# A change to a kernel

A Trainium2 kernel in Tile. Each change is traced through the code before it is run; then its result is given, and at the end why.

## The inputs

From the reference program:

~~~python
D_MODEL = 1024
BATCH = 1
SEQ = 2048
DEPTH = 1
DEC_BATCH = 8
DEC_SEQ = 8
PAST_LEN = 16384
PAGE_SIZE = 128
D_MIX = 2 * D_MODEL
W_POOL = D_MIX // 2
W_LRU = D_MIX - W_POOL
POOL_WINDOWS = (2, 4, 8, 16)
N_POOL_GROUPS = 4
POOL_GROUP = W_POOL // N_POOL_GROUPS
POOL_BUF = 15
LRU_HEADS = 8
LRU_HEAD_DIM = W_LRU // LRU_HEADS
CONV_WIDTH = 4
CONV_BUF = CONV_WIDTH - 1
LRU_C = 8.0
NORM_EPS = 1e-6
D_IN = 2 * W_POOL + 2 * W_LRU
kernel_name = "hymba_pool_rglru_decoder_step"
_drawn_inputs = setup_inputs
def setup_inputs(seed: int = 0) -> dict:
    key = jax.random.key(seed)
    ks = jax.random.split(key, 20)
    f32 = jnp.float32
    a0 = jax.random.uniform(ks[15], (DEPTH, W_LRU), f32, 0.9, 0.999)
    a_base = a0 ** (1.0 / LRU_C)
    return {
        "x_prompt": jax.random.normal(ks[0], (BATCH, SEQ, D_MODEL), f32),
        "x_sample": jax.random.normal(ks[1], (DEC_BATCH, DEC_SEQ, D_MODEL), f32),
        "state_pool": jax.random.normal(ks[2], (DEPTH, DEC_BATCH, POOL_BUF, W_POOL), f32),
        "state_conv": jax.random.normal(ks[3], (DEPTH, DEC_BATCH, CONV_BUF, W_LRU), f32),
        "state_lru": 0.5 * jax.random.normal(ks[4], (DEPTH, DEC_BATCH, W_LRU), f32),
        "norm_pre": 1.0 + 0.1 * jax.random.normal(ks[5], (DEPTH, D_MODEL), f32),
        "norm_post": 1.0 + 0.1 * jax.random.normal(ks[6], (DEPTH, D_MODEL), f32),
        "w_in": jax.random.normal(ks[7], (DEPTH, D_MODEL, D_IN), f32) * D_MODEL ** -0.5,
        "pool_w": jax.random.normal(ks[8], (DEPTH, N_POOL_GROUPS, POOL_GROUP, POOL_GROUP), f32) * POOL_GROUP ** -0.5,
        "pool_scale": 1.0 + 0.1 * jax.random.normal(ks[9], (DEPTH, W_POOL), f32),
        "conv_w": jax.random.normal(ks[10], (DEPTH, CONV_WIDTH, W_LRU), f32) * CONV_WIDTH ** -0.5,
        "conv_b": 0.02 * jax.random.normal(ks[11], (DEPTH, W_LRU), f32),
        "lru_wa": jax.random.normal(ks[12], (DEPTH, LRU_HEADS, LRU_HEAD_DIM, LRU_HEAD_DIM), f32) * LRU_HEAD_DIM ** -0.5,
        "lru_ba": 0.02 * jax.random.normal(ks[13], (DEPTH, W_LRU), f32),
        "lru_wx": jax.random.normal(ks[14], (DEPTH, LRU_HEADS, LRU_HEAD_DIM, LRU_HEAD_DIM), f32) * LRU_HEAD_DIM ** -0.5,
        "lru_bx": 0.02 * jax.random.normal(ks[16], (DEPTH, W_LRU), f32),
        "lru_lam": jnp.log(a_base) - jnp.log1p(-a_base),
        "w_out": jax.random.normal(ks[17], (DEPTH, D_MIX, D_MODEL), f32) * D_MIX ** -0.5,
    }
def setup_inputs(seed=0):
    import zlib
    import numpy as np
    out = dict(_drawn_inputs(seed))
    spreads = {}
    factors = {'lru_ba': 8.0, 'lru_bx': 7.673}
    for name, (base, spread) in spreads.items():
        noise = np.random.default_rng([zlib.crc32(name.encode()), seed]).standard_normal(out[name].shape)
        drawn = base * np.exp(spread * noise) if base else spread * noise
        out[name] = __import__('jax').numpy.asarray(drawn.astype(out[name].dtype))
    for name, factor in factors.items():
        out[name] = (out[name] * factor).astype(out[name].dtype)
    return out
~~~

## The kernel

This version passes the check below. Parts that the changes do not touch are left out, as marked.

~~~python
import math
from contextlib import ExitStack
import numpy as np
import concourse.bass as bass
import concourse.tile as tile
from concourse import mybir
from concourse._compat import with_exitstack
F32 = mybir.dt.float32
F32R = mybir.dt.float32r
I32 = mybir.dt.int32
AF = mybir.ActivationFunctionType
ALU = mybir.AluOpType
P = 128
D = 1024
KT = D // P
T_P = 2048
N_S, S_S = 8, 8
T_ALL = T_P + N_S * S_S
CW = 426
CHUNKS = [(s, min(s + CW, T_ALL)) for s in range(0, T_ALL, CW)]
NCH = len(CHUNKS)
LAST = NCH - 1
XO = 16
XR = [(s - (XO if e == T_ALL else 0), e) for s, e in CHUNKS]
assert all(b - a <= CW for a, b in XR)
PW = T_P - CHUNKS[LAST][0]
PB = 15
CB = 3
SP_ST = PB + S_S
SC_ST = CB + S_S
W_LRU_LAST = PW + N_S * SC_ST
TW = max(PB + CW, W_LRU_LAST, 512)
EW = max(PB + CW, PB + PW + N_S * SP_ST, 512)
NG = 4
WINDOWS = (2, 4, 8, 16)
NH = 8
NBLK = 16
EPS = 1e-6
LOG2E = 1.4426950408889634
LN2_HI = 0.693359375
LN2_LO = -2.12194440e-4
ROUND = 12582912.0
PIECE = 512
C_SCALE, C_CW, C_CB, C_BA, C_BX, C_LAM, C_NP = 0, 8, 40, 48, 56, 64, 72
N_PAR = 80
WIN_LATE = (3,)
T3, T1, T2, T4 = range(4)
# ... lines 48 to 56 stand in the diff
    tc: tile.TileContext,
    xt: bass.AP,
    x: bass.AP,
    w_in: bass.AP,
    w_pt: bass.AP,
    pool_w: bass.AP,
    lru_w: bass.AP,
    w_out: bass.AP,
    par: bass.AP,
    norm_post: bass.AP,
    st_pool: bass.AP,
    st_conv: bass.AP,
    st_lru: bass.AP,
    y: bass.AP,
    o_pool: bass.AP,
    o_conv: bass.AP,
    o_lru: bass.AP,
):
    nc = tc.nc
    sb = ctx.enter_context(tc.tile_pool(name="sb", bufs=1))
    ps = ctx.enter_context(tc.tile_pool(name="ps", bufs=4, space=bass.MemoryType.PSUM))
    def t_tile(name, dtype=F32):
        return sb.tile([P, TW], dtype, tag="t", bufs=T_BUFS, name=name)
    def e_tile(name):
        return sb.tile([P, EW], F32, tag="e", bufs=E_BUFS, name=name)
    def raw_tile(name):
        return sb.tile([P, 512], F32, tag="raw", bufs=RAW_BUFS, name=name)
    def half_tile(name, dtype=F32R):
        return sb.tile([P, 2, 4 * P], dtype, tag="whl", bufs=8, name=name)
    def z_psum(name):
        return ps.tile([P, 512], F32, tag="z", bufs=4, name=name)
    def s_psum(name):
        return ps.tile([P, 512], F32, tag="s", bufs=4, name=name)
    def split(hi, lo, src, hi_eng, lo_eng):
        if hi_eng is nc.scalar:
            hi_eng.copy(out=hi, in_=src)
        else:
            hi_eng.tensor_copy(out=hi, in_=src)
        lo_eng.tensor_tensor(out=lo, in0=src, in1=hi.bitcast(F32), op=ALU.subtract)
    nc.scalar.preload_act_table_set("natural_log_exp_and_others")
    parT = sb.tile([P, N_PAR], F32, name="parT")
    def col(base, i):
        return parT[:, base + i:base + i + 1]
    ones = sb.tile([P, P], F32, name="ones")
    nc.vector.memset(ones, 1.0)
    epsT = sb.tile([P, 2], F32, name="epsT")
# ... lines 103 to 108 stand in the diff
    lam4 = sb.tile([P, NH], F32, name="lam4")
    def softplus4():
        lam = parT[:, C_LAM:C_LAM + NH]
        V = nc.vector
        s8 = sb.tile([P, 6, NH], F32, name="s8")
        n8 = sb.tile([P, NH], I32, name="n8")
        z, n, r, q, e, m = (s8[:, i, :] for i in range(6))
        V.tensor_scalar(out=m, in0=lam, scalar1=-1.0, scalar2=0.0, op0=ALU.mult, op1=ALU.max)
        V.scalar_tensor_tensor(out=z, in0=lam, scalar=-1.0, in1=lam, op0=ALU.mult, op1=ALU.max)
        V.tensor_scalar(out=n, in0=z, scalar1=LOG2E, scalar2=126.0, op0=ALU.mult, op1=ALU.min)
        V.tensor_scalar(out=n, in0=n, scalar1=ROUND, scalar2=-ROUND, op0=ALU.add, op1=ALU.add)
        V.scalar_tensor_tensor(out=r, in0=n, scalar=LN2_HI, in1=z, op0=ALU.mult, op1=ALU.subtract)
        V.scalar_tensor_tensor(out=r, in0=n, scalar=LN2_LO, in1=r, op0=ALU.mult, op1=ALU.add)
        V.tensor_scalar(out=r, in0=r, scalar1=-1.0, scalar2=None, op0=ALU.max)
        V.tensor_scalar(out=q, in0=r, scalar1=1.0 / math.factorial(8), scalar2=None, op0=ALU.mult)
        for i in range(7, 0, -1):
            V.scalar_tensor_tensor(out=q, in0=q, scalar=1.0 / math.factorial(i), in1=r, op0=ALU.add, op1=ALU.mult)
        V.tensor_scalar(out=n, in0=n, scalar1=-1.0, scalar2=127.0, op0=ALU.mult, op1=ALU.add)
        V.tensor_copy(out=n8, in_=n)
        V.tensor_scalar(out=n8, in0=n8, scalar1=23, scalar2=None, op0=ALU.logical_shift_left)
        V.scalar_tensor_tensor(out=e, in0=q, scalar=1.0, in1=n8.bitcast(F32), op0=ALU.add, op1=ALU.mult)
        V.tensor_scalar(out=q, in0=e, scalar1=2.0, scalar2=None, op0=ALU.add)
        V.reciprocal(out=q, in_=q)
        V.tensor_tensor(out=e, in0=e, in1=q, op=ALU.mult)
        V.tensor_tensor(out=r, in0=e, in1=e, op=ALU.mult)
        V.tensor_scalar(out=q, in0=r, scalar1=1.0 / 15, scalar2=None, op0=ALU.mult)
        for i in range(6, 0, -1):
            V.scalar_tensor_tensor(out=q, in0=q, scalar=1.0 / (2 * i + 1), in1=r, op0=ALU.add, op1=ALU.mult)
        V.scalar_tensor_tensor(out=q, in0=q, scalar=1.0, in1=e, op0=ALU.add, op1=ALU.mult)
        V.scalar_tensor_tensor(out=q, in0=q, scalar=2.0, in1=m, op0=ALU.mult, op1=ALU.add)
        V.tensor_scalar(out=lam4, in0=q, scalar1=4.0, scalar2=None, op0=ALU.mult)
    mixed = tc.dram_tile([P, NBLK, T_ALL], F32, name="mixed")
    def load_w(blk):
        t = []
        for h in range(2):
            r = raw_tile(f"wr{blk}_{h}")
            nc.sync.dma_start(out=r, in_=w_in[blk, :, 512 * h:512 * (h + 1)])
            t.append(half_tile(f"w{blk}_{h}"))
            split(t[h][:, 0, :], t[h][:, 1, :], r, nc.scalar, nc.gpsimd)
        return t
    def load_small(src, n, name):
        r = raw_tile(name + "r")
        nc.sync.dma_start(out=r[:, :n], in_=src)
        return split_small(r, n, name)
    def split_small(r, n, name):
        t = sb.tile([P, 2, 512], F32R, tag="sw", bufs=1, name=name)
        split(t[:, 0, :n], t[:, 1, :n], r[:, :n], nc.scalar, nc.gpsimd)
        return t
    wtd = tc.dram_tile([P, 4, KT, PIECE], F32, name="wtd")
    s2d = tc.dram_tile([P, N_PAIR, 2, PIECE], F32, name="s2d")
    def tp_tile(name):
        return sb.tile([P, 512], F32, tag="tp", bufs=4, name=name)
    def half_slot(name, dtype):
        return sb.tile([P, KT * CW], dtype, tag="xn", bufs=2 * NCH, name=name)
    xn = [None] * NCH
    xraw = [None] * NCH
    def load_x(c, k0, k1):
        lo, hi = XR[c]
        W = hi - lo
        if xraw[c] is None:
            xraw[c] = half_slot(f"xr{c}", F32)
        dst = xraw[c][:, k0 * W:k1 * W].rearrange("p (k t) -> p k t", t=W)
        return nc.sync.dma_start(out=dst, in_=xt[:, k0:k1, lo:hi])
    def x_part(c, k):
        lo, hi = XR[c]
        W = hi - lo
        if xraw[c] is not None:
            return xraw[c][:, k * W:(k + 1) * W]
# ... lines 177 to 197 stand in the diff
        los = []
        def lo():
            if los:
                p, src = los.pop(0)
                lo_part(c, p, src, lo_engs[p.start // W * len(lo_engs) // KT])
        for k in range(KT):
            src = x_part(c, k)
            last = nc.vector.scalar_tensor_tensor(
                out=src, in0=src, scalar=col(C_NP, k), in1=r, op0=ALU.mult, op1=ALU.mult)
            n = 1 if xraw[c] is None or (c == 1 and k < 2) else 2
            if n == 1 or k % 2:
                k0 = k + 1 - n
                if n == 2:
# ... lines 211 to 218 stand in the diff
        return last
    def lo_part(c, p, src, eng):
        eng.tensor_tensor(out=xn[c][1][:, p], in0=src, in1=xn[c][0][:, p].bitcast(F32), op=ALU.subtract)
    def w_k(w, k):
        if len(w) == 2:
            return (w[k // 4][:, i, (k % 4) * P:(k % 4 + 1) * P] for i in range(2))
        o = k % 2 * 256 + w[4] * P
        return (w[k // 2][:, i, o:o + P] for i in range(2))
    def z_k(out, w, c, k, ext=False):
        W = XR[c][1] - XR[c][0]
        o = 0 if ext or c < LAST else XO
        wh, wl = w_k(w, k)
        xh, xl = (xn[c][i][:, k * W + o:(k + 1) * W] for i in range(2))
        nc.tensor.matmul(out, lhsT=wh, rhs=xh, start=(k == 0), stop=False)
        nc.tensor.matmul(out, lhsT=wh, rhs=xl, start=False, stop=False)
        nc.tensor.matmul(out, lhsT=wl, rhs=xh, start=False, stop=(k == KT - 1))
    def z_matmul(w, c, name, ext=False):
        lo, hi = XR[c] if ext else CHUNKS[c]
        out = z_psum(name)[:, :hi - lo]
        for k in range(KT):
            z_k(out, w, c, k, ext)
        return out
    def mm3(out, terms):
        n = len(terms)
        for i, (wh, wl, ah, al) in enumerate(terms):
            nc.tensor.matmul(out, lhsT=wh, rhs=ah, start=(i == 0), stop=False)
            nc.tensor.matmul(out, lhsT=wh, rhs=al, start=False, stop=False)
            nc.tensor.matmul(out, lhsT=wl, rhs=ah, start=False, stop=(i == n - 1))
    def seq8(ap, base, stride, off, n):
        return ap[:, base:base + N_S * stride].rearrange("p (s t) -> p s t", t=stride)[:, :, off:off + n]
    def hist_tile(name):
        return sb.tile([P, 16], F32, tag="hist", bufs=4, name=name)
    def pool_evac(blk, j, c, Z, hist, rs):
        E = e_tile(f"e{blk}_{c}")
        W = CHUNKS[c][1] - CHUNKS[c][0]
# ... lines 254 to 257 left out
        if rs is not None:
            nc.vector.tensor_tensor(out=E[:, PB:PB + W], in0=Z, in1=rs, op=ALU.mult)
        elif c < LAST:
            nc.scalar.copy(out=E[:, PB:PB + W], in_=Z)
        else:
            if hist is None:
                nc.scalar.copy(out=E[:, 0:PB + PW], in_=Z[:, XO - PB:XO + PW])
                Z = Z[:, XO:]
            else:
                nc.scalar.copy(out=E[:, PB:PB + PW], in_=Z[:, :PW])
            nc.scalar.copy(
# ... lines 269 to 271 left out
            sp = sb.tile([P, N_S, PB], F32, tag="sp", bufs=2, name=f"sp{blk}")
# ... lines 273 to 275 left out
        if c < (LAST if blk < 2 else LAST - 1):
            nh = hist_tile(f"hp{blk}_{c}")
            nc.gpsimd.tensor_copy(out=nh[:, :PB], in_=E[:, CW:CW + PB])
        return E, nh
    def pool_window(blk, g, c, E):
        w = WINDOWS[g]
        L = PB + CW if c < LAST else PB + PW + N_S * SP_ST
        src, sh = E, 1
        cur = None
        while sh < w:
            dst = (t_tile if g == 0 and c < LAST else e_tile)(f"s{blk}_{c}_{sh}")
            last = 2 * sh == w
            first = PB if last else 2 * sh - 1
            nc.vector.tensor_tensor(
                out=dst[:, first:L], in0=src[:, first:L], in1=src[:, first - sh:L - sh], op=ALU.add
# ... lines 291 to 293 left out
        d = t_tile(f"d{blk}_{c}")
        W = CHUNKS[c][1] - CHUNKS[c][0]
        if c < LAST:
            nc.vector.scalar_tensor_tensor(
                out=d[:, :W], in0=S[:, PB:PB + W], scalar=1.0 / w, in1=E[:, PB:PB + W],
                op0=ALU.mult, op1=ALU.subtract)
        else:
# ... lines 301 to 303 left out
            nc.vector.scalar_tensor_tensor(
                out=d[:, PW:W].rearrange("p (s t) -> p s t", t=S_S),
                in0=seq8(S, PB + PW, SP_ST, PB, S_S), scalar=1.0 / w,
                in1=seq8(E, PB + PW, SP_ST, PB, S_S), op0=ALU.mult, op1=ALU.subtract)
            op = sb.tile([P, N_S + 1, PB], F32, tag="op", bufs=1, name=f"op{blk}")
# ... lines 309 to 311 left out
        if c == 0:
            f = t_tile(f"df{blk}")
            nc.vector.tensor_tensor(out=f[:, :w - 1], in0=S[:, PB:PB + w - 1], in1=rcnt[:, :w - 1], op=ALU.mult)
            nc.vector.tensor_tensor(out=d[:, :w - 1], in0=f[:, :w - 1], in1=E[:, PB:PB + w - 1], op=ALU.subtract)
        if g and c < LAST:
            return d[:, :W]
        dh = t_tile(f"dh{blk}_{c}", F32R)
        dl = t_tile(f"dl{blk}_{c}", F32R)
        split(dh[:, :W], dl[:, :W], d[:, :W], nc.scalar, nc.gpsimd)
        return dh[:, :W], dl[:, :W]
    stores = []
    def pool_mm(g, c, ds, sgs, pw):
        Ys = []
        for j in range(2):
            Y = s_psum(f"y{2 * g + j}_{c}")[:, :CHUNKS[c][1] - CHUNKS[c][0]]
# ... lines 327 to 329 left out
            Ys.append(Y)
        return Ys
    def pool_out(g, c, sgs, Ys):
        lo, hi = CHUNKS[c]
        for j in range(2):
# ... lines 335 to 337 left out
            stores.append(nc.sync.dma_start(out=mixed[:, blk, lo:hi], in_=sgs[j]))
    def load_pw(g):
        return load_small(pool_w[g], 512, f"pw{g}")
    def fold_load(g, q):
        r = raw_tile(f"wt{g}_{q}")
        nc.sync.dma_start(out=r, in_=w_pt[g, q])
        h = sb.tile([P, EW], F32R, tag="e", bufs=E_BUFS, name=f"wth{g}_{q}")[:, :512]
        l = sb.tile([P, 512], F32R, tag="raw", bufs=RAW_BUFS, name=f"wtl{g}_{q}")
        split(h, l, r, nc.scalar, nc.gpsimd)
        return h, l
    def fold_mm(g, q, hr, pw):
        F = s_psum(f"f{g}_{q}")
# ... lines 350 to 358 left out
    def w_combos():
        for k in range(KT):
            r = {}
            for i, j in ((0, 0), (1, 1), (0, 1), (1, 0)):
                r[i, j] = tp_tile(f"wo{k}_{i}{j}")
# ... lines 364 to 381 left out
    def pool_direct(g, c, ds, sgs):
        lo, hi = CHUNKS[c]
        for j in range(2):
# ... lines 385 to 387 left out
            stores.append(nc.sync.dma_start(out=mixed[:, blk, lo:hi], in_=sgs[j]))
    def pool_tail(g, c, ds, sgs, pw):
        pool_out(g, c, sgs, pool_mm(g, c, ds, sgs, pw))
    def conv_stage(b, c, U, hist):
        W = CHUNKS[c][1] - CHUNKS[c][0]
        E = e_tile(f"u{b}_{c}")
        n = W if c < LAST else W_LRU_LAST
        if c < LAST:
            nc.scalar.copy(out=E[:, CB:CB + W], in_=U)
        else:
            nc.scalar.copy(out=E[:, CB:CB + PW], in_=U[:, :PW])
            nc.scalar.copy(
# ... lines 400 to 406 left out
        if c == LAST:
            nc.gpsimd.tensor_copy(out=seq8(E, CB + PW, SC_ST, 0, CB), in_=stc[:, b])
        xs = e_tile(f"xs{b}_{c}")[:, :n]
        nc.scalar.activation(
            out=xs, in_=U if c < LAST else E[:, CB:CB + n], func=AF.Identity,
            scale=col(C_CW + 8 * CB, b), bias=col(C_CB, b))
        for k in range(CB):
            nc.vector.scalar_tensor_tensor(
                out=xs, in0=E[:, k:k + n], scalar=col(C_CW + 8 * k, b), in1=xs, op0=ALU.mult, op1=ALU.add)
        nh = None
        if c < LAST:
            nh = hist_tile(f"hu{b}_{c}")
            nc.gpsimd.tensor_copy(out=nh[:, :CB], in_=E[:, CW:CW + CB])
# ... lines 420 to 424 left out
    def conv_split(b, c, xs):
        n = xs.shape[-1]
        xh = t_tile(f"xh{b}_{c}", F32R)[:, :n]
        xl = t_tile(f"xl{b}_{c}", F32R)[:, :n]
        split(xh, xl, xs, nc.scalar, nc.gpsimd)
        return xh, xl
    def gate_matmuls(b, c, xh, xl):
        lw = lws[:, :, 256 * (b % 2):256 * (b % 2) + 256]
        n = xh.shape[-1]
        R = s_psum(f"r{b}_{c}")[:, :n]
        I = s_psum(f"i{b}_{c}")[:, :n]
        mm3(R, [(lw[:, 0, 0:P], lw[:, 1, 0:P], xh, xl)])
        mm3(I, [(lw[:, 0, P:2 * P], lw[:, 1, P:2 * P], xh, xl)])
        return R, I
    def lru_gates(b, c, xs, R, I):
        n = xs.shape[-1]
        rv = half_tile(f"rv{b}_{c}", F32)
        r, v = rv[:, 0, :n], rv[:, 1, :n]
        gi = t_tile(f"tg{b}_{c}")[:, :n]
        nc.scalar.activation(out=r, in_=R, func=AF.Sigmoid, bias=col(C_BA, b))
        nc.scalar.activation(out=gi, in_=I, func=AF.Sigmoid, bias=col(C_BX, b))
        nc.scalar.activation(out=r, in_=r, func=AF.Tanh, scale=lam4[:, b:b + 1])
        nc.scalar.activation(out=v, in_=r, func=AF.Identity, bias=ones[:, 0:1])
        nc.gpsimd.tensor_tensor(out=gi, in0=gi, in1=xs, op=ALU.mult)
        return r, gi, v
    def lru_scan(b, c, r, gi, v, prev_h):
# ... lines 451 to 454 left out
        nc.scalar.activation(out=v, in_=v, func=AF.Identity, scale=2.0, bias=neg1)
        if c == LAST:
# ... lines 457 to 459 left out
        nc.vector.tensor_tensor_scan(
            out=h, data0=v, data1=gi, initial=0.0 if c == 0 else prev_h, op0=ALU.mult, op1=ALU.add)
        nh = None
        if c < LAST:
            nh = hist_tile(f"hh{b}_{c}")[:, 0:1]
            nc.gpsimd.tensor_copy(out=nh, in_=h[:, CW - 1:CW])
        return h, nh
    def lru_out(b, c, h, sg):
        lo, hi = CHUNKS[c]
        W = hi - lo
        if c < LAST:
            nc.gpsimd.tensor_tensor(out=sg, in0=sg, in1=h, op=ALU.mult)
        else:
            nc.gpsimd.tensor_copy(out=ol[:, b, 0:1], in_=h[:, PW - 1:PW])
            nc.gpsimd.tensor_copy(
                out=ol[:, b, 1:].rearrange("p (s t) -> p s t", t=1), in_=seq8(h, PW, SC_ST, SC_ST - 1, 1))
            nc.gpsimd.tensor_tensor(out=sg[:, :PW], in0=sg[:, :PW], in1=h[:, :PW], op=ALU.mult)
            s3 = sg[:, PW:W].rearrange("p (s t) -> p s t", t=S_S)
            nc.gpsimd.tensor_tensor(out=s3, in0=s3, in1=seq8(h, PW, SC_ST, CB, S_S), op=ALU.mult)
    def lru_store(s):
        b, c = STEPS[s]
        lo, hi = CHUNKS[c]
        nc.sync.dma_start(out=mixed[:, 8 + b, lo:hi], in_=S[s]["sg"])
    V, G, A = nc.vector, nc.gpsimd, nc.scalar
    WST = {0: 0, 1: 1, 8: 2}
    wst = half_slot("wst", F32)
    w9r = [raw_tile(f"w9r{h}") for h in range(2)]
    wt = {b: [half_tile(f"w{b}_{h}") for h in range(2)] for b in (0, 1, 8, 9)}
    wA, wB = wt[0] + wt[1], wt[8] + wt[9]
    def stage_w(b, h0, h1):
        o = 1024 * WST[b]
        nc.sync.dma_start(out=wst[:, o + 512 * h0:o + 512 * h1], in_=w_in[b, :, 512 * h0:512 * h1])
    def w_src(b, h):
        return wst[:, 1024 * WST[b] + 512 * h:1024 * WST[b] + 512 * (h + 1)] if b in WST else w9r[h]
    def w_hi(b, h, eng):
        (eng.copy if eng is A else eng.tensor_copy)(out=wt[b][h][:, 0, :], in_=w_src(b, h))
    def w_lo(b, h, eng):
        eng.tensor_tensor(out=wt[b][h][:, 1, :], in0=w_src(b, h), in1=wt[b][h][:, 0, :].bitcast(F32), op=ALU.subtract)
    xg = [None] * KT
    def x_g(k):
        xg[k] = t_tile(f"x0g{k}")[:, :CW]
        V.tensor_scalar(out=xg[k], in0=x_part(0, k), scalar1=col(C_NP, k), scalar2=None, op0=ALU.mult)
    def x_hi(k):
        A.copy(out=xn[0][0][:, k * CW:(k + 1) * CW], in_=xg[k])
# ... lines 504 to 519 stand in the diff
    with tc.manual_schedule():
        stage_w(0, 0, 1)
        load_x(0, 0, 1)
        nc.sync.dma_start(out=parT, in_=par)
        load_x(0, 1, 2)
        stage_w(1, 0, 1)
        load_x(0, 2, 4)
        stage_w(0, 1, 2)
        load_x(0, 4, 6)
# ... lines 529 to 539 stand in the diff
        w_hi(0, 0, A)
        w_lo(0, 0, V)
        x_g(0)
        x_hi(0)
        x_g(1)
# ... lines 545 to 551 stand in the diff
        x_hi(2)
        x_g(3)
        x_hi(3)
        x_lo(2, V)
# ... lines 556 to 562 stand in the diff
        x_hi(5)
        x_lo(4, V)
        x_g(6)
        x_hi(6)
        x_lo(5, G)
        w_hi(1, 1, V)
# ... lines 569 to 600 stand in the diff
            if k < KT:
# ... lines 602 to 634 stand in the diff
            V.tensor_tensor(out=sg, in0=Z0[2 + j], in1=r0, op=ALU.mult)
            sgs0.append(sg)
        for j in range(2):
            ds0.append(pool_window(j, 0, 0, Es[j]))
# ... lines 639 to 652 stand in the diff
            W = CHUNKS[c][1] - CHUNKS[c][0]
            Z = [z_psum(f"v{j}_{c}")[:, :W] for j in range(2)]
            E, ds, sgs = [None, None], [], []
            def evac(j):
                E[j], prev[j] = pool_evac(j, j, c, Z[j], prev[j], None)
            def gate(j):
                Zg = z_psum(f"g{j}_{c}")[:, :W]
                for k in range(KT):
# ... lines 661 to 672 stand in the diff
            if c == 1:
# ... lines 674 to 696 stand in the diff
                    z_k(Z[1], wt[1], c, k)
                evac(1)
            Ys = pool_mm(*pend)
# ... lines 700 to 706 stand in the diff
                ds.append(pool_window(len(ds), 0, c, E[len(ds)]))
            pool_out(0, c - 1, pend[3], Ys)
            if c == LAST:
                Ys = pool_mm(0, c, ds, sgs, pw0)
                pw = load_pw(1)
# ... lines 712 to 719 stand in the diff
                silus()
                fold_mm(1, 0, hr[0], pw)
                pool_out(0, c, sgs, Ys)
            pend = (0, c, ds, sgs, pw0)
    for q in range(1, 4):
        fold_q(1, q, pw)
    for j in range(2):
        load_in(wB[2 * j:2 * j + 2], 10 + j)
    combos = w_combos()
    for g in range(1, NG):
        prevE = [None, None]
        for c in range(NCH):
            with tc.issue_after(stores[-1].ins):
                for _ in range(3):
                    next(combos, None)
            W = CHUNKS[c][1] - CHUNKS[c][0]
            ds, sgs = [], []
            def values():
                for j in range(2):
                    blk = 2 * g + j
                    Z = z_matmul(wA[2 * j:2 * j + 2] if c == LAST else wA + [j], c, f"v{blk}_{c}", c == LAST)
                    if c == LAST and g + 1 == NG:
                        wv.append(load_w(16 + 8 * j))
                    E, prevE[j] = pool_evac(blk, j, c, Z, prevE[j], None)
                    ds.append(pool_window(blk, g, c, E))
            def gate_blocks():
                for j in range(2):
                    blk = 2 * g + j
                    Z = z_matmul(wB[2 * j:2 * j + 2], c, f"g{blk}_{c}")
                    if c == LAST and g + 1 < NG:
                        load_in(wB[2 * j:2 * j + 2], blk + 10)
                    sg = t_tile(f"sg{blk}_{c}")[:, :W]
                    nc.scalar.activation(out=sg, in_=Z, func=AF.Silu)
                    sgs.append(sg)
# ... lines 754 to 760 left out
            else:
                wv = []
                values()
                if c == LAST - 1:
# ... lines 765 to 767 left out
            if c < LAST:
# ... lines 769 to 771 left out
    late = sb.tile([P, LATE], F32, tag="late", bufs=1, name="late")
# ... lines 773 to 779 left out
    with tc.issue_after(last.ins):
        softplus4()
    TILES = [(s, min(s + P, T_ALL)) for s in range(0, T_ALL, P)]
    SHORT = len(TILES) - 1
    def w_job(blk, h, box):
# ... lines 785 to 788 left out
        def work(r, lo_eng):
            t = half_tile(f"w{blk}_{h}")
            box.setdefault(blk, []).append(t)
# ... lines 792 to 804 left out
    for b in range(NH):
        js = [[], [], [], [], []]
        if b == 0:
            js[0].append(gate_w_job(0))
        if b + 1 < NH:
            js[0].append(gate_w_job(b + 1))
            js[1].append(w_job(17 + b, 0, w_box))
            js[2].append(w_job(17 + b, 1, w_box))
# ... lines 813 to 820 left out
    def region(r, k, i):
        p = r * KT + k
        if p // PER_SLOT not in wslots:
            wslots[p // PER_SLOT] = half_slot(f"ws{p // PER_SLOT}", F32R)
# ... lines 825 to 840 left out
    def load_region(r, j, k0, k1, lo_eng=None):
        for k in range(k0, k1):
            w_split(r, k, w_load(j, k), lo_eng)
    def acc(i):
        while len(acc_t) <= i:
            j = len(acc_t)
            if j < 2 * ACC_SLOT:
                if j % ACC_SLOT == 0:
                    acc_slot[0] = half_slot(f"ac{j}", F32)
                o = j % ACC_SLOT * PIECE
                acc_t.append(acc_slot[0][:, o:o + PIECE])
            else:
                acc_t.append(t_tile(f"ac{j}")[:, :PIECE])
        return acc_t[i]
    ACC_SLOT = KT * CW // PIECE
    acc_slot = [None]
    def stage(name, e):
        return (raw_tile, tp_tile)[e](name)
    def load_a(i, q, e):
        lo, hi = TILES[i]
        r = stage(f"a{i}_{q}_{e}", e)
        b0 = 8 * q + 4 * e
        nc.sync.dma_start(out=r.rearrange("p (b t) -> p b t", t=P), in_=mixed[:, b0:b0 + 4, lo:hi])
        return r
    def fg_tile(name, dtype=F32R):
        return sb.tile([P, 2, 512], dtype, tag="fg", bufs=1, name=name)
# ... lines 867 to 870 left out
    def tt(out, a, b, op=ALU.subtract, eng=None):
        (eng or nc.vector).tensor_tensor(out=out, in0=a, in1=b, op=op)
    def product(bank, a, r, start, stop, c0=0, c1=PIECE):
        for k in range(KT):
# ... lines 875 to 879 left out
            nc.tensor.matmul(out, lhsT=al, rhs=wh, start=False, stop=stop and k == KT - 1)
    def product_short(bank, a, r):
        for k in range(KT):
            ah = a[k // 4][:, (k % 4) * P:(k % 4 + 1) * P]
            for i in range(2):
                nc.tensor.matmul(bank, lhsT=ah, rhs=region(r, k, i), start=(k == 0 and i == 0),
                                 stop=(k == KT - 1 and i == 1))
    A = {}
# ... lines 888 to 890 left out
    def new_bank(name):
        n_bank[0] += 1
        return (z_psum, s_psum)[n_bank[0] % 2](name)
    def load_11(g):
        raws["a", g] = [load_a(2 * g, 0, e) for e in range(2)]
    def prep_11(g, tile_fn=None):
        A["p1", g] = [split_a(f"a11_{g}_{e}", raws["a", g][e], None, tile_fn if e == 0 else None) for e in range(2)]
    def load_s3(g):
        raws["b", g] = [[load_a(2 * g + i, 0, e) for i in range(2)] for e in range(2)]
    def prep_s3(g):
        A["p7", g] = []
        for e in range(2):
            r11, r21 = raws["b", g][e]
            tt(r21, r11, r21)
            A["p7", g].append(split_a(f"s3_{g}_{e}", r21))
    def p1_mm(g):
        bank["a", g] = new_bank(f"p1_{g}")
        product(bank["a", g], A["p1", g], 0, True, True)
    def p1_out(g):
        nc.scalar.copy(out=acc(g), in_=bank["a", g])
# ... lines 911 to 913 left out
    def p7(g):
        b = new_bank(f"p7_{g}")
        product(b, A["p7", g], 1, True, True)
        tt(acc(N_PAIR + g), b, acc(g), ALU.add)
    def short_a(q):
        lo, hi = TILES[SHORT]
        n = hi - lo
        ts = []
        for e in range(2):
            t = t_tile(f"as{q}_{e}", F32R)[:, :PIECE]
            ts.append(t)
            r = stage(f"as{q}_{e}", e).rearrange("p (b t) -> p b t", t=P)[:, :, :n]
            b0 = 8 * q + 4 * e
            nc.sync.dma_start(out=r, in_=mixed[:, b0:b0 + 4, lo:hi])
# ... lines 928 to 934 left out
    def prep_s2(g):
        A["p6", g] = []
        for e in range(2):
            x1, y1, z1 = (rr[key, g][e] for key in "xyz")
            tt(y1, y1, z1, ALU.add)
            tt(x1, y1, x1)
            A["p6", g].append(split_a(f"s2_{g}_{e}", x1))
            nc.sync.dma_start(out=s2d[:, g, e, :], in_=x1)
    def prep_22(g):
        A["p4", g] = [split_a(f"a22_{g}_{e}", rr["z", g][e]) for e in range(2)]
    def prep_s1(g):
        A["p5", g] = [split_a(f"s1_{g}_{e}", rr["y", g][e]) for e in range(2)]
    def p6(g):
        b = new_bank(f"p6_{g}")
        product(b, A["p6", g], 2, True, True)
        tt(acc(2 * N_PAIR + g % 2), b, acc(g), ALU.add)
        tt(acc(N_PAIR + g), b, acc(N_PAIR + g), ALU.add)
    def p4(g):
        b = bank["c", g] = new_bank(f"p4_{g}")
        product(b, A["p4", g], 1, True, True)
        tt(acc(2 * N_PAIR + 2 + g % 2), b, acc(N_PAIR + g), ALU.add)
    def stats(i, n=P):
        return sb.tile([P, 8], F32, tag="st", bufs=3, name=f"st{i}")[:n]
    def load_res(i):
        lo, hi = TILES[i]
        xs = []
        for h in range(2):
            xr = e_tile(f"xr{i}_{h}")[:hi - lo, :PIECE]
            nc.sync.dma_start(out=xr, in_=x[lo:hi, h * PIECE:(h + 1) * PIECE])
            xs.append(xr)
        return xs
    def square(o, junk, st, g):
        nc.scalar.activation(out=junk, in_=o, func=AF.Square, accum_out=st[:, g:g + 1])
    def rsqrt_cols(st, n_sq):
        V = nc.vector
        ms, r, u = st[:, 5:6], st[:, 6:7], st[:, 7:8]
        V.tensor_scalar(out=ms, in0=st[:, 0:1], scalar1=1.0 / D, scalar2=EPS, op0=ALU.mult, op1=ALU.add)
        for g in range(1, n_sq):
            V.scalar_tensor_tensor(out=ms, in0=st[:, g:g + 1], scalar=1.0 / D, in1=ms, op0=ALU.mult, op1=ALU.add)
        nc.scalar.activation(out=r, in_=ms, func=AF.Sqrt)
        V.tensor_scalar(out=u, in0=ms, scalar1=-0.5, scalar2=None, op0=ALU.mult)
        V.reciprocal(out=r, in_=r)
        V.tensor_scalar(out=u, in0=u, scalar1=r, scalar2=r, op0=ALU.mult, op1=ALU.mult)
        V.tensor_scalar(out=r, in0=u, scalar1=1.5, scalar2=r, op0=ALU.add, op1=ALU.mult)
        return r
    def finish(i, os, r, xs):
        lo, hi = TILES[i]
        n = hi - lo
        add_eng = nc.vector if i == 2 * N_PAIR - 4 else nc.gpsimd
        for h in range(2):
            nc.vector.scalar_tensor_tensor(
                out=os[h], in0=os[h], scalar=r, in1=gp[:n, h * PIECE:(h + 1) * PIECE], op0=ALU.mult, op1=ALU.mult)
            tt(xs[h], os[h], xs[h], ALU.add, add_eng)
            nc.sync.dma_start(out=y[lo:hi, h * PIECE:(h + 1) * PIECE], in_=xs[h])
    def p5(g):
        b = new_bank(f"p5_{g}")
        product(b, A["p5", g], 0, True, True)
# ... lines 992 to 994 left out
        u2, c21, c22 = (acc(2 * N_PAIR + j) for j in (g % 2, 2 + g % 2, 4))
        u3 = acc(N_PAIR + g)
        square(c21, bank["c", g], st, 0)
        tt(c22, b, u3, ALU.add)
        tt(u3, b, u2, ALU.add)
        square(c22, b, st, 1)
        finish(i, [c21, c22], rsqrt_cols(st, 2), xs)
    def load_4(g):
        rr["w", g] = [load_a(2 * g, 1, e) for e in range(2)]
        rr["s", g] = []
        for e in range(2):
            r = stage(f"s2r{g}_{e}", e)
            nc.sync.dma_start(out=r, in_=s2d[:, g, e, :])
            rr["s", g].append(r)
    def prep_12(g):
        A["p2", g] = [split_a(f"a12_{g}_{e}", rr["w", g][e]) for e in range(2)]
    def prep_s4(g):
        A["p3", g] = []
        for e in range(2):
            s2 = rr["s", g][e]
            tt(s2, rr["w", g][e], s2)
            A["p3", g].append(split_a(f"s4_{g}_{e}", s2))
    R21, R22 = 2, 1
    def p2(g):
        b = bank["d", g] = new_bank(f"p2_{g}")
        product(b, A["p2", g], R21, True, True)
        tt(acc(g), b, acc(g), ALU.add)
    def p3(g):
        b = bank["e", g] = new_bank(f"p3_{g}")
        product(b, A["p3", g], R22, True, True)
# ... lines 1025 to 1027 left out
        c11, c12 = acc(g), acc(N_PAIR + g)
        square(c11, bank["d", g], st, 0)
        tt(c12, b, c12, ALU.add)
        square(c12, b, st, 1)
        finish(i, [c11, c12], rsqrt_cols(st, 2), xs)
    def p3_last(g):
        V = nc.vector
        i = 2 * g
        lo, hi = TILES[i]
# ... lines 1037 to 1040 left out
        c11, c12 = acc(g), acc(N_PAIR + g)
        square(c11, bank["d", g], st, 0)
# ... lines 1043 to 1047 left out
        for h, a in enumerate(halves):
            product(bs[h], A["p3", g], R22, True, True, a.start, a.stop)
        for h, a in enumerate(halves):
            tt(c12[:, a], bs[h][:, a], c12[:, a], ALU.add)
            square(c12[:, a], bs[h][:, a], st, 1 + h)
            if h == 0:
                gain(1, a, c12[:, a])
        ms = rsqrt_cols
        r = rsqrt_cols(st, 3)
        gain(1, halves[1], c12[:, halves[1]])
        for h in range(2):
            V.scalar_tensor_tensor(out=ys[h], in0=ys[h], scalar=r, in1=xs[h], op0=ALU.mult, op1=ALU.add)
            nc.sync.dma_start(out=y[lo:hi, h * PIECE:(h + 1) * PIECE], in_=ys[h])
    S_ = {}
    def short_1():
# ... lines 1063 to 1065 left out
        nc.scalar.copy(out=S_["fg"][:, 0, :], in_=b)
    def short_2():
# ... lines 1068 to 1070 left out
        tt(g, b, f, ALU.add)
    def short_3(h):
# ... lines 1073 to 1075 left out
        tt(f, b, f, ALU.add)
    def short_out():
        lo, hi = TILES[SHORT]
        n = hi - lo
# ... lines 1080 to 1082 left out
        for h in range(2):
# ... lines 1084 to 1086 left out
            tt(f[:n, :], f[:n, :], dn[:n, :], ALU.add)
            square(f[:n, :], dn[:n, :], st, h)
            os.append(f[:n, :])
# ... lines 1090 to 1092 left out
    def early(c, part):
        if part == 0:
            held[:] = [(k, w_load("b11", k)) for k in early_w.get(c, ())]
# ... lines 1096 to 1113 left out
    def gate_sg(s):
        b, c = STEPS[s]
        W = CHUNKS[c][1] - CHUNKS[c][0]
        sg = t_tile(f"lsg{b}_{c}")[:, :W]
        nc.scalar.activation(out=sg, in_=S[s]["G"], func=AF.Sigmoid)
        S[s]["sg"] = sg
    def gate_sg_mul(s):
        nc.vector.tensor_tensor(out=S[s]["sg"], in0=S[s]["sg"], in1=S[s]["G"], op=ALU.mult)
# ... lines 1122 to 1124 left out
    def gates(s):
        b, c = STEPS[s]
        t = S[s]
        R, I = gate_matmuls(b, c, *t["x"])
        t["rgv"] = lru_gates(b, c, t["xs"], R, I)
    lws = None
    V, G = nc.vector, nc.gpsimd
# ... lines 1132 to 1134 left out
    with tc.manual_schedule():
        for s, (b, c) in enumerate(STEPS):
# ... lines 1137 to 1143 left out
            if s == 0:
                pool_tail(*pend)
                lws = sb.tile([P, 2, 512], F32R, tag="sw", bufs=1, name="lws")
# ... lines 1147 to 1164 left out
            t["G"] = z_matmul(w_box[24 + b], c, f"lg{b}_{c}")
# ... lines 1166 to 1213 left out
    gp = sb.tile([P, D], F32, tag="sw", bufs=1, name="gp")
# ... lines 1215 to 1235 left out
    tail.append(("p3", N_PAIR - 1))
# ... lines 1237 to 1242 left out
    for i, (n, g) in enumerate(order):
        while n_prep < len(preps) and n_prep - i < 3:
# ... lines 1245 to 1275 left out
T_BUFS = 9
RAW_BUFS = 4
E_BUFS = 4
_OUTS = [
    ((T_ALL, D), "float32"),
# ... lines 1281 to 1284 left out
def _lay_out(inp):
    f = {k: np.asarray(v) for k, v in inp.items()}
    x = np.concatenate([f["x_prompt"].reshape(T_P, D), f["x_sample"].reshape(N_S * S_S, D)], axis=0)
    xt = x.T.reshape(KT, P, T_ALL).transpose(1, 0, 2)
    w_in = f["w_in"][0].reshape(KT, P, 32, P).transpose(2, 1, 0, 3).reshape(32, P, KT * P)
    w_pt = f["w_in"][0][:, :D].T.reshape(NG, 2, P, 4, 256).transpose(0, 3, 2, 1, 4).reshape(NG, 4, P, 512)
# ... lines 1291 to 1297 left out
    norm_post = np.broadcast_to(f["norm_post"][0], (P, D))
# ... lines 1299 to 1303 left out
def kernel(**inputs):
# ... lines 1305 to 1309 left out
    for name, a in _lay_out(inputs).items():
        a = np.ascontiguousarray(a)
        arrays[f"in_{name}"] = a
        args.append(nc.dram_tensor(f"in_{name}", a.shape, mybir.dt.from_np(a.dtype), kind="ExternalInput").ap())
    for i, (shape, dtype) in enumerate(_OUTS):
        args.append(nc.dram_tensor(f"out_{i}", shape, mybir.dt.from_np(np.dtype(dtype)), kind="ExternalOutput").ap())
# ... lines 1316 to 1319 left out
    y_p = y[:T_P].reshape(1, T_P, D)
    y_s = y[T_P:].reshape(N_S, S_S, D)
    op = op.transpose(2, 3, 0, 1).reshape(N_S + 1, PB, D)
    oc = oc.reshape(P, NH, N_S + 1, CB).transpose(2, 3, 1, 0).reshape(N_S + 1, CB, D)
    ol = ol.transpose(2, 1, 0).reshape(N_S + 1, D)
# ... lines 1325 to 1327 left out
~~~

## The check

Each version is built for the chip and then run in the instruction-level simulator with its race detector on. The run must end, and the outputs must be finite and agree with the reference within bounds. A version can fail by a data race, a semaphore race, a deadlock, NaN or inf, wrong values, a read of memory that it has not written, or a refusal by the build. The simulator fills memory that was never written with NaN and refuses most reads of bytes that still belong to an earlier tile. Tile gives a tile its slot at its first write; tiles of one tag take their slots in the order in which the code first writes them, while other ready work may be reordered; a deadlock over slots is found when the kernel is built.

## Change 1, to the kernel above

~~~diff
--- before.py
+++ after.py
@@ -48,9 +48,9 @@
 PER_SLOT = KT * CW // (2 * PIECE)
 N_PAIR = T_P // (2 * P)
 LATE = 544
-MS0_AT = 9
-MS1_AT = 5
-MS_AT = 7
+R01_AT = 3
+R_AT = 7
+N_TT = (T_ALL + P - 1) // P
 @with_exitstack
 def hymba_kernel(
     ctx: ExitStack,
@@ -103,6 +103,10 @@
     nc.vector.memset(epsT[:, 0:1], EPS)
     nc.vector.memset(epsT[:, 1:2], -1.0)
     epsT, neg1 = epsT[:, 0:1], epsT[:, 1:2]
+    ident = sb.tile([P, P], F32, name="ident")
+    nc.gpsimd.memset(ident, 1.0)
+    nc.gpsimd.affine_select(out=ident, in_=ident, pattern=[[-1, P]], compare_op=ALU.is_equal, fill=0.0,
+                            base=0, channel_multiplier=1)
     rcnt = sb.tile([P, PB], F32, name="rcnt")
     for i in range(PB):
         nc.gpsimd.memset(rcnt[:, i:i + 1], 1.0 / (i + 1))
@@ -177,21 +181,36 @@
         t = raw_tile(f"x{c}_{k}")[:, :W]
         nc.sync.dma_start(out=t, in_=xt[:, k, lo:hi])
         return t
-    def mean_sq(c, acc):
-        ms = s_psum(f"ms{c}")[:, :XR[c][1] - XR[c][0]]
-        nc.tensor.matmul(ms, lhsT=ones, rhs=acc, start=True, stop=True)
-        return ms
-    def rsqrt_table(ms, r, preload=True):
-        if preload:
-            nc.scalar.preload_act_table_set("natural_log_exp_and_others")
-        nc.scalar.activation(out=r, in_=ms, func=AF.Ln, scale=1.0 / D, bias=epsT)
+    tok = sb.tile([P, 3, N_TT], F32, name="tok")
+    tok_box = {}
+    def load_tok(i, slot):
+        lo, hi = i * P, min((i + 1) * P, T_ALL)
+        t = tok_box[i] = slot[:hi - lo, i % 3 * D:(i % 3 + 1) * D]
+        nc.sync.dma_start(out=t, in_=x[lo:hi, :])
+    def tok_square(i):
+        t = tok_box[i]
+        nc.scalar.activation(out=t, in_=t, func=AF.Square, accum_out=tok[:t.shape[0], 0, i:i + 1])
+    def tok_rsqrt(i0, i1):
+        V = nc.vector
+        ms, u, r = (tok[:, i, i0:i1] for i in range(3))
+        V.tensor_scalar(out=ms, in0=ms, scalar1=1.0 / D, scalar2=EPS, op0=ALU.mult, op1=ALU.add)
+        nc.scalar.activation(out=r, in_=ms, func=AF.Ln)
         nc.scalar.activation(out=r, in_=r, func=AF.Exp, scale=-0.5)
-    def rsqrt_newton(acc, ms, r):
-        V = nc.vector
-        V.scalar_tensor_tensor(out=acc, in0=ms, scalar=D * EPS, in1=r, op0=ALU.add, op1=ALU.mult)
-        V.scalar_tensor_tensor(out=acc, in0=acc, scalar=-0.5 / D, in1=r, op0=ALU.mult, op1=ALU.mult)
-        V.scalar_tensor_tensor(out=r, in0=acc, scalar=1.5, in1=r, op0=ALU.add, op1=ALU.mult)
-    def normalise(c, r, lo_engs, squares={}):
+        V.tensor_tensor(out=u, in0=ms, in1=r, op=ALU.mult)
+        V.scalar_tensor_tensor(out=u, in0=u, scalar=-0.5, in1=r, op0=ALU.mult, op1=ALU.mult)
+        V.scalar_tensor_tensor(out=r, in0=u, scalar=1.5, in1=r, op0=ALU.add, op1=ALU.mult)
+    def r_rows(c):
+        lo, hi = XR[c]
+        dg = tp_tile(f"dg{c}")
+        R = s_psum(f"r{c}")[:, :hi - lo]
+        for i in range(lo // P, (hi - 1) // P + 1):
+            n = min(P, T_ALL - i * P)
+            a, b = max(lo, i * P), min(hi, i * P + n)
+            nc.scalar.activation(out=dg[:n, a - lo:b - lo], in_=ident[:n, a - i * P:b - i * P], func=AF.Copy,
+                                 scale=tok[:n, 2, i:i + 1])
+            nc.tensor.matmul(R[:, a - lo:b - lo], lhsT=ones[:n, :], rhs=dg[:n, a - lo:b - lo], start=True, stop=True)
+        return R
+    def normalise(c, r, lo_engs):
         W = XR[c][1] - XR[c][0]
         if xn[c] is None:
             xn[c] = half_slot(f"xh{c}", F32R), half_slot(f"xl{c}", F32R)
@@ -211,8 +230,6 @@
                     src = xraw[c][:, k0 * W:(k + 1) * W]
                 p = slice(k0 * W, (k + 1) * W)
                 nc.scalar.copy(out=xn[c][0][:, p], in_=src)
-                for j in squares.get(k, ()):
-                    parts.append(square_part(j))
                 lo()
                 los.append((p, src))
         lo()
@@ -504,16 +521,8 @@
     def x_lo(k, eng):
         p = slice(k * CW, (k + 1) * CW)
         eng.tensor_tensor(out=xn[0][1][:, p], in0=xg[k], in1=xn[0][0][:, p].bitcast(F32), op=ALU.subtract)
-    sqt = {}
-    def square(c, k0, k1):
-        A.activation(out=sqt[c][:, k0 * CW:k1 * CW], in_=xraw[c][:, k0 * CW:k1 * CW], func=AF.Square)
-    def fold(c, eng, acc, ns):
-        W = XR[c][1] - XR[c][0]
-        for n in ns:
-            eng.tensor_tensor(out=sqt[c][:, 0:n * W] if n > 1 else acc, in0=sqt[c][:, 0:n * W],
-                              in1=sqt[c][:, n * W:2 * n * W], op=ALU.add)
     xn[0] = half_slot("xh0", F32R), half_slot("xl0", F32R)
-    sqt[0] = half_slot("sq0", F32)
+    slots = [half_slot(f"tok{i}", F32) for i in range(3)]
     r0 = sb.tile([P, LATE], F32, tag="late", bufs=1, name="r0")[:, :CW]
     Z0 = [z_psum(n)[:, :CW] for n in ("v0_0", "v1_0", "g0_0", "g1_0")]
     prevE0, ds0 = [None, None], []
@@ -529,11 +538,15 @@
         stage_w(1, 1, 2)
         load_x(0, 6, 8)
         stage_w(8, 0, 2)
+        for i in range(4):
+            load_tok(i, slots[i // 3])
         load_x(1, 0, 4)
+        for i in range(4, 6):
+            load_tok(i, slots[1])
         load_x(1, 4, 8)
+        load_tok(6, slots[2])
         for h in range(2):
             nc.sync.dma_start(out=w9r[h], in_=w_in[9, :, 512 * h:512 * (h + 1)])
-        sqt[1] = half_slot("sq1", F32)
         pw0r = raw_tile("pw0r")
         nc.sync.dma_start(out=pw0r, in_=pool_w[0])
         load_x(2, 0, 8)
@@ -545,7 +558,6 @@
         x_hi(1)
         x_lo(0, V)
         x_lo(1, G)
-        square(0, 0, 2)
         w_hi(1, 0, V)
         w_lo(1, 0, G)
         x_g(2)
@@ -556,7 +568,6 @@
         w_hi(0, 1, A)
         x_lo(3, G)
         w_lo(0, 1, V)
-        square(0, 2, 4)
         x_g(4)
         x_hi(4)
         x_g(5)
@@ -569,32 +580,18 @@
         w_lo(1, 1, G)
         x_g(7)
         x_hi(7)
-        square(0, 4, 6)
         x_lo(6, V)
         x_lo(7, V)
-        square(0, 6, 8)
-        acc0 = t_tile("xa0")[:, :CW]
-        acc1 = t_tile("xa1")[:, :CW]
-        fold(0, V, acc0, (4, 2, 1))
         w_hi(8, 0, A)
         w_lo(8, 0, G)
-        square(1, 0, 4)
-        square(1, 4, 8)
-        half = 2 * CW
-        for eng, o in ((G, 0), (V, half)):
-            eng.tensor_tensor(out=sqt[1][:, o:o + half], in0=sqt[1][:, o:o + half],
-                              in1=sqt[1][:, 2 * half + o:3 * half + o], op=ALU.add)
-        fold(1, V, acc1, (2, 1))
+        for i in range(3):
+            tok_square(i)
         w_hi(8, 1, A)
         w_lo(8, 1, G)
-        def squares(c):
-            sqt[c] = half_slot(f"sq{c}", F32)
-            square(c, 0, 4)
-            square(c, 4, 8)
-        def square_part(k):
-            t = x_part(LAST, k)
-            A.activation(out=t, in_=t, func=AF.Square)
-            return t
+        for i in range(3, 7):
+            tok_square(i)
+        for i in range(7, 9):
+            load_tok(i, slots[2])
         load_x(3, 0, KT)
         lag = 3
         for k in range(KT + lag):
@@ -602,33 +599,28 @@
                 z_k(Z0[0], wt[0], 0, k)
             if k >= lag:
                 z_k(Z0[1], wt[1], 0, k - lag)
-            if k == MS0_AT:
-                ms0 = mean_sq(0, acc0)
-        rsqrt_table(ms0, r0, False)
-        rsqrt_newton(acc0, ms0, r0)
+        for i in range(9, 12):
+            load_tok(i, slots[1])
+        tok_rsqrt(0, 7)
         for k in range(KT):
             z_k(Z0[2], wt[8], 0, k)
-            if k == MS1_AT:
-                ms1 = mean_sq(1, acc1)
         for h in range(2):
             w_hi(9, h, A)
             w_lo(9, h, G)
-        r1 = t_tile("xr1")[:, :CW]
-        rsqrt_table(ms1, r1, False)
+        for k in range(KT):
+            if k == R01_AT:
+                R0, r1 = r_rows(0), r_rows(1)
+                A.copy(out=r0, in_=R0)
+            z_k(Z0[3], wt[9], 0, k)
         Es, sgs0 = [], []
         for j in range(2):
             E, prevE0[j] = pool_evac(j, j, 0, Z0[j], None, r0)
             Es.append(E)
-        rsqrt_newton(acc1, ms1, r1)
-        for k in range(KT):
-            z_k(Z0[3], wt[9], 0, k)
-        squares(2)
-        def sums(c, eng):
-            acc = t_tile(f"xa{c}")[:, :XR[c][1] - XR[c][0]]
-            fold(c, eng, acc, (4, 2, 1))
-            return acc
-        accs = {2: sums(2, G)}
         normalise(1, r1, [V])
+        for i in range(7, 12):
+            tok_square(i)
+        for i in range(12, 17):
+            load_tok(i, slots[2])
         pw0 = split_small(pw0r, 512, "pw0")
         for j in range(2):
             sg = t_tile(f"sg{j}_0")[:, :CW]
@@ -639,14 +631,6 @@
         pend = (0, 0, ds0, sgs0, pw0)
         todo_silu = [(sg, sg) for sg in sgs0]
         prev = prevE0
-        parts = []
-        SQUARES = {3: (0, 1), 5: (2, 3)}
-        def add_parts():
-            if LAST not in accs:
-                accs[LAST] = t_tile(f"xa{LAST}")[:, :XR[LAST][1] - XR[LAST][0]]
-                G.tensor_tensor(out=accs[LAST], in0=parts.pop(0), in1=parts.pop(0), op=ALU.add)
-            while parts:
-                G.tensor_tensor(out=accs[LAST], in0=accs[LAST], in1=parts.pop(0), op=ALU.add)
         LO_ENGS = {2: [V], 3: [V, G, V, G], 4: [V, G]}
         for c in range(1, NCH):
             n = c + 1 if c < LAST else None
@@ -661,12 +645,6 @@
                     z_k(Zg, wt[8 + j], c, k)
                 sgs.append(t_tile(f"sg{j}_{c}")[:, :W])
                 return sgs[j], Zg
-            def rsqrt():
-                ms = mean_sq(n, accs[n])
-                r = t_tile(f"xr{n}")[:, :XR[n][1] - XR[n][0]]
-                rsqrt_table(ms, r, c == 1)
-                rsqrt_newton(accs[n], ms, r)
-                return r
             def silus():
                 for sg, Zg in todo_silu:
                     A.activation(out=sg, in_=Zg, func=AF.Silu)
@@ -674,23 +652,21 @@
                 for k in range(KT):
                     for j in range(2):
                         z_k(Z[j], wt[j], c, k)
-                r = rsqrt()
+                tok_rsqrt(7, 10)
+                r = r_rows(n)
                 for j in range(2):
                     evac(j)
-                squares(3)
-                accs[3] = sums(3, G)
+                for i in range(12, 17):
+                    tok_square(i)
+                tok_rsqrt(10, 17)
                 Zg = [gate(0)]
             else:
                 for k in range(KT):
                     z_k(Z[0], wt[0], c, k)
-                    if k == MS_AT and n:
-                        r = rsqrt()
+                    if k == R_AT and n:
+                        r = r_rows(n)
                 evac(0)
                 silus()
-                if c == 2:
-                    add_parts()
-                    parts = [square_part(k) for k in range(4, KT)]
-                    add_parts()
                 if n and c not in WIN_LATE:
                     ds.append(pool_window(0, 0, c, E[0]))
                 for k in range(KT):
@@ -700,7 +676,7 @@
             if c > 1:
                 Zg = [gate(0)]
             if n:
-                last = normalise(n, r, LO_ENGS[n], SQUARES if c == 1 else {})
+                last = normalise(n, r, LO_ENGS[n])
             if c == 1:
                 silus()
             while len(ds) < 2:
@@ -712,8 +688,6 @@
                 hr = [fold_load(1, 0)]
             Zg.append(gate(1))
             todo_silu = Zg
-            if c < LAST - 1:
-                nc.scalar.preload_act_table_set("natural_log_exp_and_others")
             if c == 2:
                 normalise(0, r0, [G])
             if c == LAST:
~~~

### Trace

1. The diff, in order.
- Constants: `MS*_AT` go; `R01_AT=3`, `R_AT=7`, `N_TT=(2112+127)//128=17`.
- `ident` [128,128] is built on gpsimd.
- `mean_sq`, `rsqrt_table`, `rsqrt_newton` go. New are `tok` [128,3,17], `load_tok`, `tok_square`, `tok_rsqrt`, and `r_rows` (tags "tp" and "s").
- `normalise` loses `squares`.
- The square/fold helpers go; `slots` are three tiles of tag "xn", replacing `sq0`, `sq1` and later squares.
- Loads of token tiles 0 to 6 join the opening sync queue.
- Squares and loads of 7 to 16 are spread over the prologue and c = 1.
- `r_rows` replaces the sums, before `Z0[3]`, at c = 1, and at k = 7 for c = 2 and 3.
- The partial sums and preloads go.

2. Does tag "xn" still have slots? `bufs = 2 * NCH = 10`. First writes are wst, xr0, tok0, tok1, xr1, tok2, xr2, xh0, xl0, xr3: exactly 10. `normalise(1)` needs two more. wst is finished after `w_lo(8, 1, G)`, and tok0 after `tok_square(2)`; both precede it. xh2/xl2 take xr1 and tok1, the latter done at `tok_square(11)`. xh3/xl3 take xr2 and tok2, done at `tok_square(16)` in c = 1, before `normalise(3)` in c = 2. xh4/xl4 follow xr3 and xr0, freed by `normalise(3)` and `normalise(0)`. No wait points forward.

3. Does a token tile fit its slot? A slot has 8*426 = 3408 elements. The slice `i % 3 * D:(i % 3 + 1) * D` ends at 3072 at most. It is in bounds, and exactly three token tiles fit.

4. Which bytes hold each token tile? Tiles 0,1,2 go to slots[0]; 3,4,5 to slots[1]; 6,7,8 to slots[2] at offsets 0, 1024, 2048. Tiles 9,10,11 reuse slots[1], whose squares 3 to 5 were issued before; Tile orders those loads behind them. Then `for i in range(12, 17): load_tok(i, slots[2])` gives offsets 0, 1024, 2048, 0, 1024. The squares of 6 to 8 precede it, so that reuse is ordered. Tiles 15 and 16, however, land where 12 and 13 stand, with no square between.

5. Are 12 and 13 squared earlier? The squares are `range(7, 12)` before the loads and `for i in range(12, 17): tok_square(i)` in c = 1 after all five. Hence `tok_square(12)` reads the rows of tile 15 and writes their squares in place. `tok_square(15)` then squares those squares. Tile 13 has rows 0 to 63 from tile 16 and its own rows 64 to 127. `tok_square(16)` squares already squared data. Same-slot dependencies order all of this, so it is not a race. The reciprocal roots of tiles 15 and 16 become clearly wrong: x is standard normal, the mean fourth power is about 3 instead of 1, so r is about 0.58 instead of 1. Finite wrong values are certain for tokens 1920 to 2111, if the run gets that far.

6. Who writes every element of `tok` that `tok_rsqrt` reads? Full tiles write 128 partitions of `tok[:t.shape[0], 0, i:i+1]`. For i = 16, `lo, hi = 2048, 2112`, so `t` has 64 rows and only `tok[0:64, 0, 16]` is written. `tok` is its own tile, with no memset in the printed lines.

7. Who reads that column? `tok_rsqrt(0, 7)` and `tok_rsqrt(7, 10)` take full columns, all written: squares 0 to 6 and 7 to 9 precede them. `tok_rsqrt(10, 17)` uses `tok[:, i, i0:i1]`, all 128 partitions of columns 10 to 16. Its first `V.tensor_scalar(out=ms, in0=ms, ...)` therefore reads `tok[64:128, 0, 16]`, 64 elements that nothing wrote. They hold NaN, and Ln, Exp and the Newton lines carry it into `tok[64:128, 2, 16]`.

8. Does the NaN go further? `r_rows` takes `n = min(P, T_ALL - i * P) = 64` for i = 16 and reads `tok[:64, 2, 16]`, `ident[:64]` and `dg[:64]`. The NaN stays out of the matmul and the outputs. The read itself still occurs in a vector instruction, on every schedule.

9. Are the `r_rows` operands sound? c = 0 spans tiles 0 to 3, c = 1 tiles 3 to 6, c = 2 tiles 6 to 9, c = 3 tiles 9 to 13, and c = 4, from 1688, tiles 13 to 16. Each required `tok_rsqrt` comes earlier. At c = 0, i = 3 covers columns 384 to 425; at c = 1, i = 3 starts at `ident[:, 42:128]` and writes `dg` columns 0 to 85. Several `start=True` matmuls share one bank, each on its own columns and finishing in one product. The Trainium skill's page "PSUM — Partial Sum Buffer" says that such a start clears bits and not data, so earlier columns survive. ScalarE copies and VectorE multiplies read one PSUM operand each, which is legal.

10. Is there PSUM or "tp" pressure? At the end of the prologue R0 and r1 hold two of four "s" banks; `A.copy(out=r0, in_=R0)` frees one. Afterwards one R and two Y tiles are live. `dg` uses one of four "tp" slots and is released after its matmuls. Nothing blocks. The persistent growth is 512 bytes for `ident` and 204 for `tok` per partition, before padding; the complete total cannot be formed.

11. Weighing: two faults are certain. The overwritten token tiles give finite wrong values, seen only when outputs are compared. The read of 64 unwritten elements of `tok` occurs in c = 1, during the run, before any comparison. Its NaN never leaves `tok`, so if the simulator let it pass, wrong values would be the result. The forecast is that the unwritten read is met first.

Verdict before the run: it reads memory that it has not written, or goes out of bounds (chance of passing: 3 in 100).

### Result

The version read memory that it had not written, or went out of bounds.

~~~text
RuntimeError: Attempt to read data for sbuf tensor tok_93 (id: 12) accessed memory that's partially uninitialized
~~~

## Trying a fix

Steps 6 and 7 found it: `tok_93` is `tok`, partially uninitialized at `tok[64:128, 0, 16]` when `tok_rsqrt(10, 17)` reads it. A memset of that column supplies the values. Step 5's overwritten tiles also need mending: 15 and 16 go to `slots[1]`, whose squares precede the loads.

~~~diff
--- before.py
+++ after.py
@@ -183,4 +183,5 @@
         return t
     tok = sb.tile([P, 3, N_TT], F32, name="tok")
+    nc.vector.memset(tok[:, 0, N_TT - 1:N_TT], 0.0)
     tok_box = {}
     def load_tok(i, slot):
@@ -621,5 +622,5 @@
             tok_square(i)
         for i in range(12, 17):
-            load_tok(i, slots[2])
+            load_tok(i, slots[2 if i < 15 else 1])
         pw0 = split_small(pw0r, 512, "pw0")
         for j in range(2):
~~~

Column 16 is now written on all 128 partitions; its idle rows give a finite root that `r_rows` never reads. Tiles 12 to 14 keep `slots[2]`, and 15 and 16 take bytes of squared tiles 9 and 10. The last use of `slots[1]` moves to `tok_square(16)`, still before `normalise(2)`, so no slot wait turns forward. No space is added. A later hidden fault, perhaps in `r_rows`, is the remaining risk. Chance of passing: 86 in 100.

The patched version passed the check.

The run confirms that the patched version passes the check; it was not run on a chip. The memset cures the unwritten read, and the split over `slots[1]` and `slots[2]` gives all five late token tiles bytes of their own. Neither hunk was run alone. The loads of tiles 15 and 16 now wait for squares 9 and 10, and `slots[1]` stays in use until `tok_square(16)`.

## Why change 1 failed

The rule comes from the check's text: a version can fail by a read of memory that it has not written, as here, even though no output uses those bytes. Before the change, `mean_sq` summed squares with a matmul over whole chunks, so no short token tile set how many partitions were written.

The unwritten rows need a value but no meaning. The Trainium skill's VectorE page describes the 128 lanes as independent, so in the Vector lines stale values in partitions 64 to 127 could not reach the used ones. The Ln and Exp lines act per element, and `r_rows` reads only `tok[:64, 2, 16]`. For this read only the checker objects (chip behaviour not run), so the memset serves the check alone; the second hunk is the one that mends values. The overwritten token tiles are a separate fault, which would give a chip wrong values.

The trace in hindsight. Steps 6 and 7 decided it. Recounted, the ten first "xn" slots, 3072 of 3408 elements, and the column spans 384 to 425 and 0 to 85 hold. The failing run settles that the unwritten read is met before any comparison of outputs, as step 11 forecast.

The second fault, in steps 4 and 5, had already happened in that run, because the refused read waits for squares 12 to 16; the run stopped before a comparison of outputs could show it. The patched version lacks it. Step 5 names tokens 1920 to 2111. Tokens 1536 to 1727, in tiles 12 and 13, would also have had roots from other tokens' rows.

Step 1 is wrong on one place: the first two `r_rows` calls do not stand before `Z0[3]` but inside its loop, at `k == R01_AT`, after its products for k = 0 to 2. Nothing in the verdict rests on that.

Step 10 formed no SBUF total; since the run reached the read of `tok`, the build found space and no slot deadlock.

To carry over. When per-row statistics move into one column per token tile, compare the partitions that the short last tile writes with those that a batched step over the columns reads. When several tiles share a slot by an index that wraps, such as `i % 3`, check that in program order each tile's last use comes before its bytes are loaded again.
